# A change to a kernel

A Trainium2 kernel in Tile for eight cores. Each change is traced through the code before it is run; then its result is given, and at the end why.

## The inputs

From the reference program:

~~~python
D_MODEL = 1024
BATCH = 1
SEQ = 256
DEPTH = 2
N_HEADS = 8
HEAD_DIM = 64
V_HEAD_DIM = 2 * HEAD_DIM
ATTN_QK_W = N_HEADS * 2 * HEAD_DIM
ATTN_V_W = N_HEADS * V_HEAD_DIM
Q_BLOCK = 128
CONV_W = 1024
CONV_K = 3
NUM_BUCKETS = 32
MAX_DISTANCE = 128
FF_DENSE = 2816
N_EXPERTS = 8
TOP_K = 2
FF_EXPERT = 3584
RMS_EPS = 1e-6
IN_W = 2 * ATTN_QK_W + ATTN_V_W + 3 * CONV_W + 2 * D_MODEL
N_DENSE_LAYERS = (DEPTH + 1) // 2
N_MOE_LAYERS = DEPTH // 2
kernel_name = "hybrid_diffattn_shortconv_moe_trunk"
_drawn_inputs = setup_float32
def setup_float32(seed: int = 0) -> dict:
    key = jax.random.key(0)
    ks = jax.random.split(key, 17)
    f32 = jnp.float32
    nrm = lambda k, shape, s: (jax.random.normal(k, shape, f32) * s)
    x = jax.random.normal(ks[0], (BATCH, SEQ, D_MODEL), f32)
    rel_bias = nrm(ks[1], (NUM_BUCKETS, N_HEADS), 0.5)
    mix_norm_g = 1.0 + nrm(ks[2], (DEPTH, D_MODEL), 0.02)
    w_in = nrm(ks[3], (DEPTH, D_MODEL, IN_W), D_MODEL ** -0.5)
    lam_qk = nrm(ks[4], (DEPTH, 4, HEAD_DIM), 0.1)
    subln_g = 1.0 + nrm(ks[5], (DEPTH, V_HEAD_DIM), 0.02)
    conv_w = nrm(ks[6], (DEPTH, CONV_K, CONV_W), CONV_K ** -0.5)
    w_o_attn = nrm(ks[7], (DEPTH, ATTN_V_W, D_MODEL), ATTN_V_W ** -0.5)
    w_o_conv = nrm(ks[8], (DEPTH, CONV_W, D_MODEL), CONV_W ** -0.5)
    w_o = nrm(ks[9], (DEPTH, D_MODEL, D_MODEL), D_MODEL ** -0.5)
    ffn_norm_g = 1.0 + nrm(ks[10], (DEPTH, D_MODEL), 0.02)
    dense_w_gate_up = nrm(ks[11], (N_DENSE_LAYERS, D_MODEL, 2 * FF_DENSE), D_MODEL ** -0.5)
    dense_w_down = nrm(ks[12], (N_DENSE_LAYERS, FF_DENSE, D_MODEL), FF_DENSE ** -0.5)
    router_w = nrm(ks[13], (N_MOE_LAYERS, D_MODEL, N_EXPERTS), D_MODEL ** -0.5)
    expert_w_gate_up = nrm(ks[14], (N_MOE_LAYERS, N_EXPERTS, D_MODEL, 2 * FF_EXPERT), D_MODEL ** -0.5)
    expert_w_down = nrm(ks[15], (N_MOE_LAYERS, N_EXPERTS, FF_EXPERT, D_MODEL), FF_EXPERT ** -0.5)
    final_norm_g = 1.0 + nrm(ks[16], (D_MODEL,), 0.02)
    return {"x": x, "rel_bias": rel_bias, "mix_norm_g": mix_norm_g, "w_in": w_in,
            "lam_qk": lam_qk, "subln_g": subln_g, "conv_w": conv_w,
            "w_o_attn": w_o_attn, "w_o_conv": w_o_conv, "w_o": w_o,
            "ffn_norm_g": ffn_norm_g, "dense_w_gate_up": dense_w_gate_up,
            "dense_w_down": dense_w_down, "router_w": router_w,
            "expert_w_gate_up": expert_w_gate_up, "expert_w_down": expert_w_down,
            "final_norm_g": final_norm_g}
def setup_float32(seed=0):
    import zlib
    import numpy as np
    out = dict(_drawn_inputs(seed))
    spreads = {}
    factors = {}
    for name, (base, spread) in spreads.items():
        noise = np.random.default_rng([zlib.crc32(name.encode()), seed]).standard_normal(out[name].shape)
        drawn = base * np.exp(spread * noise) if base else spread * noise
        out[name] = __import__('jax').numpy.asarray(drawn.astype(out[name].dtype))
    for name, factor in factors.items():
        out[name] = (out[name] * factor).astype(out[name].dtype)
    return out
def setup_inputs():
    return {k: jnp.asarray(v).astype(jnp.bfloat16) for k, v in setup_float32(0).items()}
~~~

## The kernel

This version passes the check below. Parts that the changes do not touch are left out, as marked.

~~~python
import math
import numpy as np
import ml_dtypes
import concourse.bass as bass
import concourse.tile as tile
from concourse import mybir
BF = mybir.dt.bfloat16
F32 = mybir.dt.float32
H = mybir.dt.float16
I32 = mybir.dt.int32
U32 = mybir.dt.uint32
ALU = mybir.AluOpType
ACT = mybir.ActivationFunctionType
AX = mybir.AxisListType
CORES = ("core_a", "core_b", "hbm")
GROUPS = [list(range(8))]
EPS = 1e-6
FFD = 352
NCH = 14
CAP = 96
# ... lines 21 to 41 left out
def _consts():
    oh = np.zeros((33, 384), np.float32)
    for j in range(384):
        d = 255 - j
        if d >= 0:
            oh[_bucket(d), j] = 8.0
        else:
            oh[32, j] = -1e30
    return oh.astype(ml_dtypes.bfloat16)
def kernel(tc, ins, outs):
    nc = tc.nc
    out = outs[0]
    V, S, P, T = nc.vector, nc.scalar, nc.gpsimd, nc.tensor
# ... lines 55 to 67 left out
    es = ExitStack()
    with es:
        cp = es.enter_context(tc.sbuf_pool(name="cp", bufs=1))
        wp = es.enter_context(tc.sbuf_pool(name="wp", bufs=1))
        ring = es.enter_context(tc.sbuf_pool(name="ring", bufs=NRING))
        wk = es.enter_context(tc.sbuf_pool(name="wk", bufs=1))
        acc = es.enter_context(tc.psum_pool(name="acc", bufs=4))
# ... lines 75 to 82 stand in the diff
            if len(hist) >= OUTSTANDING:
                tc.add_manual_dep(
                    ins_.ins, hist[-OUTSTANDING].ins.name,
                    mybir.DependencyInfo(mybir.DependencyClass.Sync, mybir.DependencyReason.DATA),
                    reason="bounded load queue")
            hist.append(ins_)
            return ins_
        def pk(ap):
            return ap.rearrange("(p k) c -> p k c", k=8)
# ... lines 92 to 99 stand in the diff
            last = {}
            for i in list(nc.cur_bb.bb.instructions):
                if getattr(i, 'engine', None) not in (mybir.EngineType.PE, mybir.EngineType.DVE, mybir.EngineType.Activation):
                    continue
                p = last.get(i.engine)
                if p is not None:
                    tc.add_manual_dep(i, p.name, mybir.DependencyInfo(
                        mybir.DependencyClass.NoSync, mybir.DependencyReason.DATA), reason="program order")
# ... lines 108 to 113 stand in the diff
                T.matmul(wps[:], lhsT=wsrc[:, 0:128], rhs=wsrc[:], start=True, stop=True)
        warm(7)
        xt = cp.tile([128, 2, 1024], BF, name="xt")
# ... lines 117 to 134 stand in the diff
        V.memset(onesf[:], 1.0)
        w_in = {}
        def load_win(l):
            src = pk(ins["w_in"][l])
            for k in range(8):
                t = wtile()
                bulk(t[:], src[:, k, :])
                w_in[l, k] = t
        wo = {}
        def load_wo(l):
            for nm in ("w_o_conv", "w_o_attn", "w_o"):
                t = wtile()
                t3 = t[:].rearrange("p (k c) -> p k c", k=8)
# ... lines 148 to 153 stand in the diff
        gsrc = pk(ins["dense_w_gate_up"][0]).rearrange("p k (t c) -> p k t c", t=2)
        wgu = []
        for k in range(8):
            t = wtile()
            t3 = t[:, 0:2 * FFD].rearrange("p (t c) -> p t c", t=2)
            bulk(t3, gsrc[:, k, :, bass.ds(pid_sp * FFD, FFD)])
            wgu.append(t3)
        wdn = []
        dsrc = ins["dense_w_down"][0]
        for j in range(3):
# ... lines 164 to 166 left out
            wdn.append(t)
        iof = cp.tile([128, 264], F32, name="iof")
        nc.sync.dma_start(iof[:], iod[:, :])
        iota1, iota8, identf = iof[:, 0:128], iof[:, 128:136], iof[:, 136:264]
        gfb = cp.tile([128, 128], BF, name="gfb")
        nc.sync.dma_start(gfb[:], ins["final_norm_g"][:].unsqueeze(0).to_broadcast([128, 128]))
        wrt = cp.tile([128, 8, 8], BF, name="wrt")
        nc.sync.dma_start(wrt[:], pk(ins["router_w"][0]))
        load_win(1)
        load_wo(1)
        g32 = cp.tile([128, 4, 8], F32, name="g32")
        V.tensor_copy(g32[:], gsm[:])
        xT, xss = [], []
        for h in range(2):
            ps = aux.tile([128, 8, 128], BF, name="xtp", tag="aux")
            xv = xt[:, h, :].rearrange("t (p k) -> t k p", k=8)
            for k in range(8):
                T.transpose(ps[:, k, :], xv[:, k, :], identb)
            t = wk.tile([128, 8, 128], H, name=f"xa{h}", tag=f"xa{h}")
            for i in range(2):
# ... lines 187 to 192 stand in the diff
            xss.append(ss)
        def rb_(name, shape):
            return cp.tile(shape, H, name=name)
        zr = [rb_(f"zr{h}", [128, 8, 128]) for h in range(2)]
        cr = [rb_(f"cr{h}", [128, 8, 128]) for h in range(2)]
        ar = [rb_(f"ar{h}", [128, 8, 128]) for h in range(2)]
        mr = [rb_(f"mr{h}", [128, 8, 128]) for h in range(2)]
        pr = [rb_(f"pr{h}", [128, 8, 128]) for h in range(2)]
        fr = cp.tile([128, 8, 132], F32, name="fr")
        x1r = [[rb_(f"x1r{i}{h}", [128, 8, 128]) for h in range(2)] for i in range(2)]
        yr = x1r[1][0]
        shared = [t[:] for t in (*zr, *cr, *ar, *mr, *pr, fr, *x1r[0], *x1r[1])]
# ... lines 205 to 215 left out
        A2A = "R p S f -> S p R f"
        REMAP = "R (a b) f -> S (R a) b f"
        def sig(o, e):
            S.activation(e, e, ACT.Ln, bias=1.0)
            S.activation(o, e, ACT.Exp, scale=-1.0)
        def sq_of(xa, h):
            sq = wk.tile([128, 8, 128], H, name="sq", tag=f"sq{h}")
            V.tensor_tensor(sq[:], xa[:], xa[:], ALU.mult)
            return sq
        def rs_of(sq, h):
            ps = aux.tile([128, 128], F32, name="ssp", tag="aux")
            for k in range(8):
                T.matmul(ps[:], lhsT=ones, rhs=sq[:, k, :], start=(k == 0), stop=(k == 7))
            r = wk.tile([128, 128], F32, name="rs", tag=f"rs{h}")
            rsq(r[:], ps[:], 1.0 / 1024)
            return r
        qz = []
        for h in range(2):
            t = cp.tile([128, 2, 128], H, name=f"qz{h}")
            P.memset(t[:], 0.0)
            qz.append(t)
        def z_mm(pss, l, xa, h, k, m, first):
            T.matmul(pss[m // 4][:, m % 4, :], lhsT=w_in[l, k][:, m * 128:(m + 1) * 128], rhs=xa[h][:, k, :],
                     start=first, stop=(k == 7), skip_group_check=True)
        def z_out(pss, r, h):
            zs = wk.tile([128, 8, 128], H, name=f"zs{h}", tag=f"zs{h}")
            for i in range(2):
                V.tensor_tensor(zs[:, 4 * i:4 * i + 4, :], pss[i][:], r[:].unsqueeze(1).to_broadcast([128, 4, 128]), ALU.mult)
            xchg(zr[h][:], zs[:], A2A, a2a=True)
        st = {}
        def conv(l, h):
# ... lines 247 to 263 stand in the diff
            S.activation(g[:], zr[h][:, 6:8, :], ACT.Exp, scale=-1.0)
            sig(g[:], g[:])
            st[f"tg{h}"] = g
        def vt(h):
            ps = aux.tile([128, 128], H, name="vps", tag="aux")
            T.transpose(ps[:], zr[h][:, 2, :], ident)
            v = wk.tile([128, 128], H, name=f"v{h}", tag=f"v{h}")
            S.activation(v[:], ps[:], ACT.Copy)
            st[f"v{h}"] = v
        def at1(l, h):
            nk = 128 * (h + 1)
            sp = acc.tile([128, 2, 256], F32, name="sp", tag="acc")
            for m in range(2):
                T.matmul(sp[:, m, :nk], lhsT=ident, rhs=bias[:, 256 - nk:256], start=(m == 0), stop=False, skip_group_check=True)
            for m in range(2):
                V.tensor_copy(qz[h][64 * m:64 * m + 64, m, :], zr[h][64 * m:64 * m + 64, 0, :])
            for m in range(2):
                for kb in range(h + 1):
                    T.matmul(sp[:, m, kb * 128:(kb + 1) * 128], lhsT=qz[h][:, m, :],
                             rhs=zr[kb][:, 1, :], start=False, stop=True, skip_group_check=True)
            nmx = wk.tile([128, 2], F32, name="nmx", tag=f"nmx{h}")
            V.tensor_reduce(nmx[:], sp[:, :, :nk], AX.X, ALU.max)
            V.tensor_scalar(nmx[:], nmx[:], -0.125, None, ALU.mult)
            st["sp", h], st["nmx", h] = sp, nmx
        def at2(l, h):
            nk = 128 * (h + 1)
            sp, nmx = st["sp", h], st["nmx", h]
            pe = wk.tile([128, 2, 256], F32, name="pe", tag=f"pe{h}")
            sm = wk.tile([128, 2], F32, name="sm", tag=f"sm{h}")
            for m in (1, 0):
                S.activation(pe[:, m, :nk], sp[:, m, :nk], ACT.Exp, bias=nmx[:, m:m + 1], scale=0.125, accum_out=sm[:, m:m + 1])
            st["pe", h], st["sm", h] = pe, sm
        def at3(l, h):
            nk = 128 * (h + 1)
            pe, sm = st["pe", h], st["sm", h]
            rc = wk.tile([128, 2], F32, name="rc", tag=f"rc{h}")
            V.reciprocal(rc[:, 1:2], sm[:, 1:2])
            V.scalar_tensor_tensor(rc[:, 0:1], rc[:, 1:2], nlam[:, l:l + 1], sm[:, 0:1], ALU.mult, ALU.mult)
            w = wk.tile([128, 256], H, name="wd", tag=f"wd{h}")
            V.scalar_tensor_tensor(w[:, :nk], pe[:, 1, :nk], rc[:, 0:1], pe[:, 0, :nk], ALU.mult, ALU.add)
            wtp = aux.tile([128, 2, 128], H, name="wtp", tag="aux")
            for kb in range(h + 1):
                T.transpose(wtp[:, kb, :], w[:, kb * 128:(kb + 1) * 128], ident)
            wT = wk.tile([128, 2, 128], H, name="wT", tag=f"wT{h}")
            V.tensor_copy(wT[:, :h + 1, :], wtp[:, :h + 1, :])
# ... lines 309 to 314 stand in the diff
            V.tensor_scalar(dg[:], ident, e0[:], None, ALU.mult)
            osq = wk.tile([128, 128], H, name="osq", tag=f"osq{h}")
            S.activation(osq[:], op[:, 0, :], ACT.Square)
# ... lines 318 to 324 stand in the diff
            S.activation(orr[:], oss[:], ACT.Ln, scale=1.0 / 128)
            S.activation(orr[:], orr[:], ACT.Exp, scale=-0.5)
            a = wk.tile([128, 128], H, name=f"a{h}", tag=f"a{h}")
            V.scalar_tensor_tensor(a[:], op[:, 0, :], smf[:, 6 + l:7 + l], orr[:], ALU.mult, ALU.mult)
            xchg(ar[h][:], a[:], REMAP, sizes={"b": 8})
        def oconv_mm(l, h):
            cps = aux.tile([128, 128], F32, name="cps", tag="aux")
            for k in range(8):
                T.matmul(cps[:], lhsT=wo["w_o_conv", l][:, k, :], rhs=cr[h][:, k, :], start=(k == 0), stop=(k == 7))
            st["cps", h] = cps
        def oconv_v(h):
            mc = wk.tile([128, 128], F32, name=f"mc{h}", tag=f"mc{h}")
            V.tensor_tensor(mc[:], st["cps", h][:], st[f"tg{h}"][:, 1, :], ALU.mult)
            st["mc", h] = mc
        def oattn(l, h):
# ... lines 340 to 345 stand in the diff
            V.tensor_tensor(mb[:], ma[:], st["mc", h][:], ALU.add)
            xchg(mr[h][:], mb[:], REMAP, sizes={"b": 8})
        def add_res(ps, h, dst, nm):
            xb = wk.tile([128, 128], H, name=f"xb{h}", tag=f"xb{h}")
            V.tensor_tensor(xb[:], ps[:], xres[h][:], ALU.add)
            xchg(dst[h][:], xb[:], REMAP, sizes={"b": 8})
            xn = cp.tile([128, 128], F32, name=f"{nm}{h}")
            V.tensor_tensor(xn[:], ps[:], xres[h][:], ALU.add)
            xres[h] = xn
        def oproj(l, h, dst):
            ops = aux.tile([128, 128], F32, name="ops", tag="aux")
            for k in range(8):
                T.matmul(ops[:], lhsT=wo["w_o", l][:, k, :], rhs=mr[h][:, k, :], start=(k == 0), stop=(k == 7))
            add_res(ops, h, dst, f"xn{l}")
        def fold_gu(ks):
            for k in ks:
                f = wgu[k].bitcast(H)
                V.tensor_scalar(f, wgu[k], g32[:, 2, k:k + 1], None, ALU.mult)
                wgu[k] = f
        def fold_in(ks):
            for k in ks:
                f = w_in[1, k][:].bitcast(H)
# ... lines 368 to 403 stand in the diff
            sq = sq_of(xa[h], h)
            gps = []
            for j in range(3):
                n = min(128, FFD - 128 * j)
                gp = acc.tile([128, 2, 256], F32, name="gp", tag="acc")
                gps.append(gp)
                for t in range(2):
                    for k in range(8):
                        T.matmul(gp[:n, t, :128], lhsT=wgu[k][:, t, 128 * j:128 * j + n], rhs=xa[h][:, k, :],
                                 start=(k == 0), stop=(k == 7), skip_group_check=True)
                if j == 0:
                    r = rs_of(sq, h)
            return gps, r
        def ffn_act(gps, r, h):
            hid = wk.tile([128, 3, 128], H, name=f"hid{h}", tag=f"hid{h}")
            ths, t1s = [], []
            for j in range(3):
                n = min(128, FFD - 128 * j)
                gs = wk.tile([128, 2, 128], F32, name="gs", tag=("pe0", "pe1", "gs2")[j])
                V.tensor_tensor(gs[:n], gps[j][:n, :, :128], r[:n].unsqueeze(1).to_broadcast([n, 2, 128]), ALU.mult)
                th = wk.tile([128, 128], F32, name="th", tag=f"th{j}")
                S.activation(th[:n], gs[:n, 0, :], ACT.Exp, scale=-1.0)
                sig(th[:n], th[:n])
                t1 = wk.tile([128, 128], F32, name="t1", tag=f"t1{j}")
                V.tensor_tensor(t1[:n], gs[:n, 0, :], gs[:n, 1, :], ALU.mult)
                ths.append(th)
                t1s.append(t1)
            for j in range(3):
                n = min(128, FFD - 128 * j)
                V.tensor_tensor(hid[:n, j, :], t1s[j][:n], ths[j][:n], ALU.mult)
            return hid
        def ffn_down(hid, h):
            pb = wk.tile([128, 8, 128], H, name=f"pb{h}", tag=f"zs{h}")
            dps = [acc.tile([128, 4, 128], F32, name="dps", tag="acc") for _ in range(2)]
            for j in range(3):
                n = min(128, FFD - 128 * j)
                for m in range(8):
                    T.matmul(dps[m // 4][:, m % 4, :], lhsT=wdn[j][:n, m * 128:m * 128 + 128], rhs=hid[:n, j, :],
                             start=(j == 0 and m % 4 == 0), stop=(j == 2), skip_group_check=True)
            V.tensor_copy(pb[:, 0:4, :], dps[0][:])
            S.activation(pb[:, 4:8, :], dps[1][:], ACT.Copy)
            xchg(pr[h][:], pb[:], A2A, a2a=True)
        def ffn_sum(h, dst):
            sps = aux.tile([128, 128], F32, name="sps", tag="aux")
            for k in range(8):
# ... lines 449 to 456 stand in the diff
        S.dma_start(smr[:, 0:6].rearrange("p (a b) -> p a b", a=6), ins["conv_w"][:, :, :].rearrange("l k (c o) -> c (l k) o", o=1))
        S.dma_start(smr[:, 6:8].rearrange("p (a b) -> p a b", a=2), ins["subln_g"][:, :].rearrange("l (c o) -> c l o", o=1))
        r0 = []
        dgx = []
        for h in range(2):
            d = wk.tile([128, 128], F32, name="dgx", tag=f"dgx{h}")
            V.tensor_scalar(d[:], ident, xss[h][:], None, ALU.mult)
            dgx.append(d)
        smf = cp.tile([128, 8], F32, name="smf")
        V.tensor_copy(smf[:], smr[:, 0:8])
        for l in range(2):
            V.tensor_scalar(smf[:, 6 + l:7 + l], smf[:, 6 + l:7 + l], 1.0 - lam_init[l], None, ALU.mult)
# ... lines 469 to 473 left out
        V.tensor_reduce(lsm[:], lpr[:].rearrange("p a b c -> p (a b) c"), AX.X, ALU.add)
        lex = cp.tile([1, 4], F32, name="lex")
        S.activation(lex[:], lsm[:], ACT.Exp)
        lam1 = cp.tile([1, 2], F32, name="lam1")
        for l in range(2):
            V.tensor_tensor(lam1[:, l:l + 1], lex[:, 2 * l + 1:2 * l + 2], lex[:, 2 * l:2 * l + 1], ALU.subtract)
            V.tensor_scalar(lam1[:, l:l + 1], lam1[:, l:l + 1], -lam_init[l], None, ALU.add)
        onef = cp.tile([1, 128], F32, name="onef")
        V.memset(onef[:], 1.0)
        for k, zh in ((0, 0), (1, 0), (0, 1), (2, 0), (3, 0), (1, 1), (4, 0), (2, 1),
                      (5, 0), (6, 0), (3, 1), (7, 0), (4, 1), (5, 1), (6, 1), (7, 1)):
            for m in range(8):
                z_mm(zp[zh], 0, xT, zh, k, m, k == 0 and m % 4 == 0)
            if (k, zh) == (3, 0):
                for h in range(2):
                    ps = aux.tile([128, 128], F32, name="ssp", tag="aux")
                    T.matmul(ps[:], lhsT=onesf[:], rhs=dgx[h][:], start=True, stop=True)
# ... lines 491 to 506 stand in the diff
                nlam = cp.tile([128, 2], F32, name="nlam")
                V.tensor_copy(nlam[:], lps[:, 0:2])
            if (k, zh) in ((7, 0), (7, 1)):
                z_out(zp[zh], r0[zh], zh)
        xres = []
        for h in range(2):
            ps = aux.tile([128, 128], BF, name="xrp", tag="aux")
            T.transpose(ps[:], xr[:, h, :], identb)
            t = cp.tile([128, 128], F32, name=f"xres{h}")
            V.tensor_copy(t[:], ps[:])
            xres.append(t)
        mix_a(0)
# ... lines 519 to 532 stand in the diff
            for m in range(8):
                for k in range(8):
                    z_mm(pss, 1, x1r[1], h, k, m, k == 0)
                if m == 1:
                    r = rs_of(sq, h)
# ... lines 538 to 544 stand in the diff
        def wr_prep(i):
            if i == 0:
# ... lines 547 to 552 stand in the diff
        egu = pk(ins["expert_w_gate_up"][0, 0])
        edn = ins["expert_w_down"][0, 0].rearrange("(c j p) d -> c p j d", j=2, p=128)
        def load_chunk(c):
            g_, u_, d_ = [], [], []
            for hf in range(2):
                for lst, off in ((g_, 0), (u_, 3584)):
                    t = wtile()
                    t3 = t[:].rearrange("p (k c) -> p k c", k=4)
                    bulk(t3, egu[:, 4 * hf:4 * hf + 4, off + 256 * c:off + 256 * c + 256])
                    lst.append(t3)
            for hf in range(2):
                t = wtile()
                bulk(t[:], edn[c][:, hf, :])
                d_.append(t)
            return g_, u_, d_
        for c in range(NCH):
            g_, u_, d_ = load_chunk(c)
# ... lines 570 to 575 stand in the diff
            lg = aux.tile([128, 16], F32, name="lg", tag="aux")
            for k in range(8):
                T.matmul(lg[:], lhsT=xa[h][:, k, :], rhs=wr2[:, k, :], start=(k == 0), stop=(k == 7))
            tp = acc.tile([128, 8, 128], H, name="tp", tag="acc")
            for k in range(8):
                T.transpose(tp[:, k, :], xa[h][:, k, :], ident)
            l0 = wk.tile([128, 8], F32, name="l0", tag="l0")
            V.tensor_copy(l0[:], lg[:, 8:16])
            lo = wk.tile([128, 8], F32, name="lo", tag="lo")
            V.tensor_tensor(lo[:], lg[:, 0:8], l0[:], ALU.add)
            mx = wk.tile([128, 8], F32, name="mx", tag=f"mx{h}")
            mi = wk.tile([128, 8], U32, name="mi", tag="mi")
            V.max_with_indices(mx[:], mi[:], lo[:])
            ix = wk.tile([128, 2], F32, name="ix", tag=f"ix{h}")
            V.tensor_copy(ix[:], mi[:, 0:2])
            s2 = wk.tile([128, 8], F32, name="s2", tag=f"s2{h}")
            V.tensor_scalar(s2[:], iota8, ix[:, 1:2], None, ALU.is_equal)
# ... lines 593 to 607 stand in the diff
            T.matmul(pp[:], lhsT=utri, rhs=sl[:], start=(h == 0), stop=True)
            p1 = cp.tile([128, 8], F32, name=f"pos{h}")
            V.scalar_tensor_tensor(p1[:], pp[:], 1.0, sl[:], ALU.add, ALU.mult)
            pos1.append(p1)
# ... lines 612 to 625 stand in the diff
            for k in range(4):
# ... lines 627 to 636 stand in the diff
            mx, (ix, s2), rt = mxs[h], ixs[h], rts[h]
            df = wk.tile([128, 1], F32, name="df", tag="df")
            V.tensor_tensor(df[:], mx[:, 0:1], mx[:, 1:2], ALU.subtract)
            V.tensor_tensor(df[:], df[:], rt[:], ALU.mult)
            th = wk.tile([128, 1], F32, name="gth", tag="gth")
            S.activation(th[:], df[:], ACT.Exp, scale=-1.0)
            gg = wk.tile([128, 2], F32, name="gg", tag="gg")
            V.tensor_scalar(gg[:, 0:1], th[:], 1.0, None, ALU.add)
            V.reciprocal(gg[:, 0:1], gg[:, 0:1])
            V.tensor_tensor(gg[:, 1:2], th[:], gg[:, 0:1], ALU.mult)
# ... lines 647 to 649 left out
            V.tensor_scalar(c1[:], iota8, ix[:, 0:1], gg[:, 0:1], ALU.is_equal, ALU.mult)
            V.tensor_tensor(c[:], c[:], c1[:], ALU.add)
            cw.append(c)
        sds = []
        def st_v(h, e0):
            for e in range(4):
                d = wk.tile([128, CAP], H, name="sd", tag="sd", bufs=4)
                V.tensor_scalar(d[:], iota1[:, :CAP], pos1[h][:, e0 + e:e0 + e + 1], cw[h][:, e0 + e:e0 + e + 1], ALU.is_equal, ALU.mult)
                sds.append(d)
        def st_t(h, e0):
            tp = aux.tile([128, 4, 128], H, name="stp", tag="aux")
            for e in range(4):
                T.transpose(tp[:CAP, e, :], sds.pop(0)[:], ident)
            S.activation(ST[:CAP, h, e0:e0 + 4, :], tp[:CAP], ACT.Copy)
        def xtok(h):
            ps = aux.tile([128, 128], F32, name="xkp", tag="aux")
            T.transpose(ps[:], xres[h][:], identf)
            t = cp.tile([128, 128], F32, name=f"xtk{h}")
            V.tensor_copy(t[:], ps[:])
            xtk.append(t)
# ... lines 670 to 672 left out
        def count():
            ps = aux.tile([128, 8], F32, name="cnt", tag="aux")
            for h in range(2):
                T.matmul(ps[:], lhsT=ones, rhs=sel[h][:], start=(h == 0), stop=(h == 1))
            mxc = wk.tile([128, 1], F32, name="mxc", tag="mxc")
            V.tensor_reduce(mxc[:], ps[:], AX.X, ALU.max)
            V.tensor_scalar(flag[:], mxc[0:1, :], float(CAP), None, ALU.is_gt)
        def fill(c):
# ... lines 681 to 691 left out
            elif c == 11:
                V.memset(fs[:, 130:132], 0.0)
                for h in range(2):
                    w_ = cp.tile([128, 2], F32, name=f"ow{h}")
                    V.tensor_copy(w_[:, 0:1], pos1[h][:, bass.ds(pid_v, 1)])
                    V.tensor_copy(w_[:, 1:2], cw[h][:, bass.ds(pid_v, 1)])
                    V.tensor_scalar(w_[:, 0:1], w_[:, 0:1], float(CAP), w_[:, 1:2], ALU.is_gt, ALU.mult)
                    ow.append(w_)
        yps = [aux.tile([128, 512], F32, name=f"yp{i}", tag="aux") for i in range(2)]
        hids = {}
        def down(c):
            for jj in range(2):
                for i in range(2):
                    T.matmul(yps[i][:CAP], lhsT=hids[c][:, jj, :], rhs=wd[c][jj][:, 512 * i:512 * i + 512],
                             start=(c == 0 and jj == 0), stop=(c == NCH - 1 and jj == 1))
        for c in range(NCH):
            gp = acc.tile([128, 2, 2, 128], F32, name="gp", tag="acc")
            for t, w in ((0, wg), (1, wu)):
                for jj in range(2):
                    for k in range(8):
                        T.matmul(gp[:, t, jj, :CAP], lhsT=w[c][k // 4][:, k % 4, jj * 128:jj * 128 + 128], rhs=he[:, k, :],
                                 start=(k == 0), stop=(k == 7), skip_group_check=True)
            th = wk.tile([128, 2, CAP], F32, name="eth", tag=f"pe{c % 2}")
            S.activation(th[:], gp[:, 0, :, :CAP], ACT.Exp, scale=-1.0)
            sig(th[:], th[:])
            t1 = wk.tile([128, 2, CAP], F32, name="et1", tag=f"sq{c % 2}")
            V.tensor_tensor(t1[:], th[:], gp[:, 0, :, :CAP], ALU.mult)
            hd = wk.tile([128, 2, CAP], H, name="hd", tag="hd", bufs=4)
            V.tensor_tensor(hd[:], t1[:], gp[:, 1, :, :CAP], ALU.mult)
            hids[c] = hd
            if c >= 2:
                down(c - 2)
# ... lines 724 to 729 stand in the diff
        xchg(yr[:CAP], ys[:CAP], A2A, a2a=True)
# ... lines 731 to 737 stand in the diff
                t = wk.tile([128, 8, 128], H, name="hx", tag=f"xa{h}")
                V.tensor_tensor(t[:], xa[h][:], r[:].unsqueeze(1).to_broadcast([128, 8, 128]), ALU.mult)
                V.tensor_tensor(t[:], t[:], g32[:, 3, :].unsqueeze(2).to_broadcast([128, 8, 128]), ALU.mult)
                hx.append(t)
            yo = [[acc.tile([128, 512], F32, name="yo", tag="acc") for _ in range(2)] for _ in range(2)]
            for c in range(NCH):
                (g_, u_, d_) = load_chunk(c)
                for jj in range(2):
                    gp = aux.tile([128, 2, 256], F32, name="go", tag="aux")
                    for t, w in ((0, g_), (1, u_)):
                        for h in range(2):
                            for k in range(8):
                                T.matmul(gp[:, t, 128 * h:128 * h + 128], lhsT=w[k // 4][:, k % 4, jj * 128:jj * 128 + 128],
                                         rhs=hx[h][:, k, :], start=(k == 0), stop=(k == 7), skip_group_check=True)
                    th = wk.tile([128, 256], F32, name="oth", tag="pe0")
                    S.activation(th[:], gp[:, 0, :], ACT.Exp, scale=-1.0)
                    sig(th[:], th[:])
                    V.tensor_tensor(th[:], th[:], gp[:, 0, :], ALU.mult)
                    hd = wk.tile([128, 2, 128], H, name="ohd", tag="hd", bufs=4)
                    V.tensor_tensor(hd[:].rearrange("p a b -> p (a b)"), th[:], gp[:, 1, :], ALU.mult)
                    for h in range(2):
                        for i in range(2):
                            T.matmul(yo[h][i][:], lhsT=hd[:, h, :], rhs=d_[jj][:, 512 * i:512 * i + 512],
                                     start=(c == 0 and jj == 0), stop=(c == NCH - 1 and jj == 1))
            for h in range(2):
                yw = wk.tile([128, 8, 128], H, name="yw", tag=f"sq{h}")
# ... lines 764 to 767 left out
            for h in range(2):
                ps = aux.tile([128, 128], F32, name="ops2", tag="aux")
                for k in range(8):
                    T.matmul(ps[:], lhsT=ident, rhs=pr[h][:, k, :], start=(k == 0), stop=(k == 7))
                V.tensor_tensor(xtk[h][:], ps[:], xtk[h][:], ALU.add)
        for h in range(2):
            ps = acc.tile([128, 128], F32, name="fps", tag="acc")
            for e in range(8):
                T.matmul(ps[:], lhsT=ST[:CAP, h, e, :], rhs=yr[:CAP, e, :], start=(e == 0), stop=(e == 7))
            xf = wk.tile([128, 128], F32, name="xf", tag=f"xf{h}")
            V.tensor_tensor(xf[:], ps[:], xtk[h][:], ALU.add)
            V.tensor_tensor(fs[:, 64 * h:64 * h + 64].bitcast(H), xf[:], gfb[:], ALU.mult)
            junk = wk.tile([128, 128], H, name="junk", tag="junk")
# ... lines 781 to 792 stand in the diff
~~~

## The check

Each version is built for the chip and then run in the instruction-level simulator with its race detector on. The run must end, and the outputs must be finite and agree with the reference within bounds. A version can fail by a data race, a semaphore race, a deadlock, NaN or inf, wrong values, a read of memory that it has not written, or a refusal by the build. The simulator fills memory that was never written with NaN and refuses most reads of bytes that still belong to an earlier tile. Tile gives a tile its slot at its first write; tiles of one tag take their slots in the order in which the code first writes them, while other ready work may be reordered; a deadlock over slots is found when the kernel is built. The race detector takes semaphore waits and drains, with what follows from them, as order. Queue order serves between TensorE's matmuls and transposes, except in the row-tile case below; on another engine it does not order a compute instruction's write after an earlier compute instruction's read, whatever the distance. It also counts as data races, when nothing orders them, two engines on one PSUM bank and 32-partition quadrant, reads included; two matmuls from different row tiles of one tiling mode into one bank and quadrant; and two Pool instructions in which different Q7 cores both read or both write the same 16 partitions, the cores being counted from each operand's start partition. A wait on an engine's compute instruction covers its earlier compute instructions. Most reads of SBUF or PSUM bytes last written under another tensor's name are refused, padding included.

## Change 1, to the kernel above

~~~diff
--- before.py
+++ after.py
@@ -75,8 +75,6 @@
         aux = es.enter_context(tc.psum_pool(name="aux", bufs=3))
         dum = es.enter_context(tc.psum_pool(name="dum", bufs=1))
         dp = es.enter_context(tc.tile_pool(name="dp", bufs=1, space=bass.MemoryType.DRAM))
-        pid_sp = nc.sync.partition_id()
-        pid_v = V.partition_id()
         hist = []
         def bulk(o, i):
             ins_ = nc.sync.dma_start(o, i)
@@ -92,8 +90,6 @@
         def rsq(o, i, scale):
             S.activation(o, i, ACT.Ln, scale=scale, bias=epst[:i.shape[0]])
             S.activation(o, o, ACT.Exp, scale=-0.5)
-        epst = cp.tile([128, 1], F32, name="epst")
-        V.memset(epst[:], EPS)
         def wtile():
             return ring.tile([128, 1024], BF, name="wt", tag="wt")
         def pin():
@@ -108,6 +104,8 @@
                 last[i.engine] = i
         wsrc = cp.tile([128, 512], H, name="wsrc")
         V.memset(wsrc[:], 0.5)
+        epst = cp.tile([128, 1], F32, name="epst")
+        V.memset(epst[:], EPS)
         wps = dum.tile([128, 512], F32, name="wps")
         def warm(n):
             for _ in range(n):
@@ -117,18 +115,18 @@
         xsrc = ins["x"][0].rearrange("(h p) d -> p h d", p=128)
         for h in range(2):
             bulk(xt[:, h, :], xsrc[:, h, :])
+        gsm = cp.tile([128, 4, 8], BF, name="gsm")
         cst = cp.tile([128, 384], H, name="cst")
         S.dma_start(cst[:], cdram[:, 0:384])
         ident, ones, utri = cst[:, 0:128], cst[:, 128:256], cst[:, 256:384]
-        gsm = cp.tile([128, 4, 8], BF, name="gsm")
         S.dma_start(gsm[:, 0:2, :], ins["mix_norm_g"].rearrange("l (p k) -> p l k", k=8))
-        S.dma_start(gsm[:, 2:4, :], ins["ffn_norm_g"].rearrange("l (p k) -> p l k", k=8))
-        S.preload_act_table_set("natural_log_exp_and_others")
         rb = cp.tile([33, 1], BF, name="rb")
         V.memset(rb[:], 1.0)
         S.dma_start(rb[0:32, :], ins["rel_bias"][:, :])
         oh = cp.tile([33, 384], BF, name="oh")
         S.dma_start(oh[:], ohd[:, :])
+        S.dma_start(gsm[:, 2:4, :], ins["ffn_norm_g"].rearrange("l (p k) -> p l k", k=8))
+        S.preload_act_table_set("natural_log_exp_and_others")
         identb = cp.tile([128, 128], BF, name="identb")
         V.tensor_copy(identb[:], ident)
         onesf = cp.tile([128, 128], F32, name="onesf")
@@ -148,6 +146,7 @@
                 bulk(t3, pk(ins[nm][l]))
                 wo[nm, l] = t3
         load_win(0)
+        pid_sp = nc.sync.partition_id()
         xr = cp.tile([128, 2, 128], BF, name="xr")
         nc.sync.dma_start(xr[:], xsrc[:, :, bass.ds(pid_sp * 128, 128)])
         load_wo(0)
@@ -187,6 +186,18 @@
                 V.tensor_tensor(t[:, 4 * i:4 * i + 4, :], ps[:, 4 * i:4 * i + 4, :],
                                 g32[:, 0, 4 * i:4 * i + 4].unsqueeze(2).to_broadcast([128, 4, 128]), ALU.mult)
             xT.append(t)
+            if h == 0:
+                rbb = cp.tile([33, 128], BF, name="rbb")
+                V.tensor_copy(rbb[:], rb[:].to_broadcast([33, 128]))
+                bps = aux.tile([128, 512], F32, name="bps", tag="aux")
+                T.matmul(bps[:, :384], lhsT=rbb[:], rhs=oh[:], start=True, stop=True)
+                brow = cp.tile([128, 384], BF, name="brow")
+                V.tensor_copy(brow[:], bps[:, :384])
+                bdr = dp.tile([128, 384], BF, name="bdr")
+                nc.sync.dma_start(bdr[:, :], brow[:])
+                bias = cp.tile([128, 256], BF, name="bias")
+                skew = bdr[:, :].flatten()[127:127 + 128 * 383].rearrange("(p c) -> p c", c=383)[:, 0:256]
+                nc.sync.dma_start(bias[:], skew)
             ss = wk.tile([128, 1], F32, name=f"xss{h}")
             jk = wk.tile([128, 1024], H, name="xsq", tag="sq0")
             S.activation(jk[:], xt[:, h, :], ACT.Square, accum_out=ss[:])
@@ -247,17 +258,20 @@
             z = zr[h]
             u = wk.tile([128, 130], F32, name=f"u{h}", tag=f"u{h}")
             if h == 0:
-                V.memset(u[:, 0:2], 0.0)
+                P.memset(u[:, 0:2], 0.0)
             else:
-                V.tensor_copy(u[:, 0:2], st["u0"][:, 128:130])
-            V.tensor_tensor(u[:, 2:130], z[:, 3, :], z[:, 5, :], ALU.mult)
+                P.tensor_copy(u[:, 0:2], st["u0"][:, 128:130])
+            P.tensor_tensor(u[:, 2:130], z[:, 3, :], z[:, 5, :], ALU.mult)
             st[f"u{h}"] = u
             y = wk.tile([128, 128], F32, name=f"cy{h}", tag=f"cy{h}")
-            V.tensor_scalar(y[:], u[:, 2:130], smf[:, 3 * l + 2:3 * l + 3], None, ALU.mult)
-            V.scalar_tensor_tensor(y[:], u[:, 1:129], smf[:, 3 * l + 1:3 * l + 2], y[:], ALU.mult, ALU.add)
-            V.scalar_tensor_tensor(y[:], u[:, 0:128], smf[:, 3 * l:3 * l + 1], y[:], ALU.mult, ALU.add)
+            y1 = wk.tile([128, 128], F32, name=f"cz{h}", tag=f"cz{h}")
+            P.tensor_scalar(y[:], u[:, 2:130], smf[:, 3 * l + 2:3 * l + 3], None, ALU.mult)
+            P.tensor_scalar(y1[:], u[:, 1:129], smf[:, 3 * l + 1:3 * l + 2], None, ALU.mult)
+            P.tensor_tensor(y[:], y[:], y1[:], ALU.add)
+            P.tensor_scalar(y1[:], u[:, 0:128], smf[:, 3 * l:3 * l + 1], None, ALU.mult)
+            P.tensor_tensor(y[:], y[:], y1[:], ALU.add)
             cs = wk.tile([128, 128], H, name=f"cs{h}", tag=f"cs{h}")
-            V.tensor_tensor(cs[:], y[:], z[:, 4, :], ALU.mult)
+            P.tensor_tensor(cs[:], y[:], z[:, 4, :], ALU.mult)
             xchg(cr[h][:], cs[:], REMAP, sizes={"b": 8})
         def gates(h):
             g = wk.tile([128, 2, 128], F32, name=f"tg{h}", tag=f"tg{h}")
@@ -309,6 +323,9 @@
             op = acc.tile([128, 2, 128], F32, name="op", tag="acc")
             for kb in range(h + 1):
                 T.matmul(op[:, 0, :], lhsT=st[f"v{kb}"][:], rhs=wT[:, kb, :], start=(kb == 0), stop=(kb == h))
+            st["op", h] = op
+        def at3b(h):
+            sm, op = st["sm", h], st["op", h]
             e0 = wk.tile([128, 1], F32, name="e0", tag=f"e0{h}")
             V.scalar_tensor_tensor(e0[:], sm[:, 0:1], 128 * EPS, sm[:, 0:1], ALU.mult, ALU.mult)
             dg = wk.tile([128, 128], H, name="dg", tag=f"dg{h}")
@@ -318,7 +335,7 @@
             oss = aux.tile([128, 128], F32, name="oss", tag="aux")
             T.matmul(oss[:], lhsT=ones, rhs=dg[:], start=True, stop=False)
             T.matmul(oss[:], lhsT=ones, rhs=osq[:], start=False, stop=True)
-            st["op", h], st["oss", h] = op, oss
+            st["oss", h] = oss
         def at4(l, h):
             op, oss = st["op", h], st["oss", h]
             orr = wk.tile([128, 128], F32, name="orr", tag=f"orr{h}")
@@ -340,6 +357,9 @@
             aps = aux.tile([128, 128], F32, name="aps", tag="aux")
             for k in range(8):
                 T.matmul(aps[:], lhsT=wo["w_o_attn", l][:, k, :], rhs=ar[h][:, k, :], start=(k == 0), stop=(k == 7))
+            st["aps", h] = aps
+        def oattn_v(l, h):
+            aps = st["aps", h]
             ma = wk.tile([128, 128], F32, name=f"ma{h}", tag=f"ma{h}")
             V.tensor_tensor(ma[:], aps[:], st[f"tg{h}"][:, 0, :], ALU.mult)
             mb = wk.tile([128, 128], H, name=f"mb{h}", tag=f"mb{h}")
@@ -368,36 +388,39 @@
                 V.tensor_scalar(f, w_in[1, k][:], g32[:, 1, k:k + 1], None, ALU.mult)
                 w_in[1, k] = f
         def mix_a(l):
+            conv(l, 0)
             at1(l, 0)
             at2(l, 0)
             vt(0)
             if l == 0:
-                warm(5)
-            conv(l, 0)
+                warm(3)
         def mix_b(l, fill=lambda i: None):
             at3(l, 0)
             at1(l, 1)
+            conv(l, 1)
+            at3b(0)
+            at2(l, 1)
             at4(l, 0)
-            at2(l, 1)
             vt(1)
-            warm(2)
-            conv(l, 1)
             gates(0)
-            oconv_mm(l, 0)
             warm(2)
             at3(l, 1)
+            oconv_mm(l, 0)
+            at3b(1)
             oconv_v(0)
+            oattn(l, 0)
             at4(l, 1)
-            oattn(l, 0)
+            oattn_v(l, 0)
             gates(1)
             oconv_mm(l, 1)
             oconv_v(1)
             fill(0)
-            warm(4)
+            warm(3)
             oattn(l, 1)
+            oattn_v(l, 1)
             fill(1)
             oproj(l, 0, x1r[0])
-            warm(5)
+            warm(4)
             oproj(l, 1, x1r[0])
             warm(4)
         def ffn_up(xa, h):
@@ -449,8 +472,6 @@
                 T.matmul(sps[:], lhsT=ident, rhs=pr[h][:, k, :], start=(k == 0), stop=(k == 7))
             add_res(sps, h, dst, "xf")
         zp = [[acc.tile([128, 4, 128], F32, name=f"zp{i}", tag="acc") for i in range(2)] for _ in range(2)]
-        rbb = cp.tile([33, 128], BF, name="rbb")
-        V.tensor_copy(rbb[:], rb[:].to_broadcast([33, 128]))
         lqb = cp.tile([1, 2, 4, 64], BF, name="lqb")
         S.dma_start(lqb[:], ins["lam_qk"][:, :, :].unsqueeze(0))
         smr = cp.tile([128, 16], BF, name="smr")
@@ -491,16 +512,6 @@
                     r = wk.tile([128, 128], F32, name="rs", tag=f"rs{h}")
                     rsq(r[:], ps[:], 1.0 / 1024)
                     r0.append(r)
-            if (k, zh) == (4, 0):
-                bps = aux.tile([128, 512], F32, name="bps", tag="aux")
-                T.matmul(bps[:, :384], lhsT=rbb[:], rhs=oh[:], start=True, stop=True)
-                brow = cp.tile([128, 384], BF, name="brow")
-                V.tensor_copy(brow[:], bps[:, :384])
-                bdr = dp.tile([128, 384], BF, name="bdr")
-                nc.sync.dma_start(bdr[:, :], brow[:])
-                bias = cp.tile([128, 256], BF, name="bias")
-                skew = bdr[:, :].flatten()[127:127 + 128 * 383].rearrange("(p c) -> p c", c=383)[:, 0:256]
-                nc.sync.dma_start(bias[:], skew)
             if (k, zh) == (5, 0):
                 lps = aux.tile([128, 512], F32, name="lps", tag="aux")
                 T.matmul(lps[:, 0:2], lhsT=onef[:], rhs=lam1[:], start=True, stop=True)
@@ -519,14 +530,15 @@
         mix_b(0, lambda i: fold_gu(range(4)) if i == 0 else fold_gu(range(4, 8)))
         g0 = ffn_up(x1r[0], 0)
         hid0 = ffn_act(*g0, 0)
-        fold_in(range(0, 3))
+        g1 = ffn_up(x1r[0], 1)
         ffn_down(hid0, 0)
-        g1 = ffn_up(x1r[0], 1)
         hid1 = ffn_act(*g1, 1)
+        ffn_down(hid1, 1)
         ffn_sum(0, x1r[1])
-        ffn_down(hid1, 1)
-        warm(4)
-        fold_in(range(3, 8))
+        fold_in(range(0, 4))
+        warm(2)
+        ffn_sum(1, x1r[1])
+        fold_in(range(4, 8))
         def z1(h, mid=None):
             sq = sq_of(x1r[1][h], h)
             pss = [acc.tile([128, 4, 128], F32, name=f"zp{i}", tag="acc") for i in range(2)]
@@ -538,7 +550,7 @@
                 if m == 3 and mid:
                     mid()
             z_out(pss, r, h)
-        z1(0, lambda: ffn_sum(1, x1r[1]))
+        z1(0)
         z1(1, lambda: mix_a(1))
         wrf = cp.tile([128, 8, 8], F32, name="wrf")
         wr2 = cp.tile([128, 8, 16], BF, name="wr2")
@@ -547,6 +559,7 @@
                 V.tensor_tensor(wrf[:], wrt[:], g32[:, 3, :].unsqueeze(2).to_broadcast([128, 8, 8]), ALU.mult)
                 V.tensor_copy(wr2[:, :, 0:8], wrf[:])
                 V.tensor_tensor(wr2[:, :, 8:16], wrf[:], wr2[:, :, 0:8], ALU.subtract)
+                st["pid"] = V.partition_id()
         mix_b(1, wr_prep)
         xa = x1r[0]
         wg, wu, wd = [], [], []
@@ -570,6 +583,7 @@
             wg.append(g_)
             wu.append(u_)
             wd.append(d_)
+        pid_v = st["pid"]
         htok, sel, cw, pos1, D = [], [], [], [], []
         lgs, tps, mxs, ixs, rts = [], [], [], [], []
         for h in range(2):
@@ -593,15 +607,17 @@
             sl = cp.tile([128, 8], H, name=f"sel{h}")
             V.scalar_tensor_tensor(sl[:], iota8, ix[:, 0:1], s2[:], ALU.is_equal, ALU.add)
             sel.append(sl)
-            ss = wk.tile([128, 1], F32, name="tss", tag="tss")
-            jk = wk.tile([128, 1024], H, name="tsq", tag="sq0")
+            ht = cp.tile([128, 8, 128], H, name=f"ht{h}")
+            if h == 0:
+                S.activation(ht[:, 0:4, :], tp[:, 0:4, :], ACT.Copy)
+            ss = wk.tile([128, 1], F32, name="tss", tag=f"tss{h}")
+            jk = wk.tile([128, 1024], H, name="tsq", tag=f"sq{h}")
             S.activation(jk[:], tp[:].rearrange("p a b -> p (a b)"), ACT.Square, accum_out=ss[:])
             rt = wk.tile([128, 1], F32, name="rt", tag=f"rt{h}")
             rsq(rt[:], ss[:], 1.0 / 1024)
-            ht = cp.tile([128, 8, 128], H, name=f"ht{h}")
-            S.activation(ht[:, 0:4, :], tp[:, 0:4, :], ACT.Copy, scale=rt[:])
-            if h == 0:
-                S.activation(ht[:, 4:8, :], tp[:, 4:8, :], ACT.Copy, scale=rt[:])
+            if h == 1:
+                S.activation(ht[:, 0:4, :], tp[:, 0:4, :], ACT.Copy)
+            V.tensor_copy(ht[:, 4:8, :], tp[:, 4:8, :])
             pp = aux.tile([128, 8], F32, name="pp", tag="aux")
             if h == 1:
                 T.matmul(pp[:], lhsT=ones, rhs=sel[0][:], start=True, stop=False)
@@ -612,14 +628,13 @@
             pe_ = wk.tile([128, 1], F32, name="pe_", tag="pe_")
             V.tensor_copy(pe_[:], p1[:, bass.ds(pid_v, 1)])
             d = cp.tile([128, CAP], H, name=f"D{h}")
-            V.tensor_scalar(d[:], iota1[:, :CAP], pe_[:], None, ALU.is_equal)
+            V.tensor_scalar(d[:], iota1[:, :CAP], pe_[:], rt[:], ALU.is_equal, ALU.mult)
             D.append(d)
-            if h == 1:
-                V.tensor_scalar(ht[:, 4:8, :], tp[:, 4:8, :], rt[:], None, ALU.mult)
             htok.append(ht)
             mxs.append(mx)
             ixs.append((ix, s2))
             rts.append(rt)
+            warm(2)
         he = cp.tile([128, 8, CAP], H, name="he")
         for i in range(2):
             gps = acc.tile([128, 4, 128], F32, name="gps", tag="acc")
@@ -627,10 +642,11 @@
                 for h in range(2):
                     T.matmul(gps[:, k, :CAP], lhsT=htok[h][:, 4 * i + k, :], rhs=D[h][:], start=(h == 0), stop=(h == 1), skip_group_check=True)
             if i == 0:
-                for k in range(4):
-                    S.activation(he[:, k, :], gps[:, k, :CAP], ACT.Copy, scale=g32[:, 3, k:k + 1])
+                V.tensor_tensor(he[:, 0:4, :], gps[:, :, :CAP], g32[:, 3, 0:4].unsqueeze(2).to_broadcast([128, 4, CAP]), ALU.mult)
             else:
-                V.tensor_tensor(he[:, 4:8, :], gps[:, :, :CAP], g32[:, 3, 4:8].unsqueeze(2).to_broadcast([128, 4, CAP]), ALU.mult)
+                for k in range(2):
+                    S.activation(he[:, 4 + k, :], gps[:, k, :CAP], ACT.Copy, scale=g32[:, 3, 4 + k:5 + k])
+                V.tensor_tensor(he[:, 6:8, :], gps[:, 2:4, :CAP], g32[:, 3, 6:8].unsqueeze(2).to_broadcast([128, 2, CAP]), ALU.mult)
         ST = cp.tile([128, 2, 8, 128], H, name="ST")
         xtk = []
         def gates2(h):
@@ -724,6 +740,7 @@
             fill(c)
         down(NCH - 2)
         down(NCH - 1)
+        warm(8)
         ys = wk.tile([128, 8, 128], H, name="ys", tag="zs0")
         V.tensor_copy(ys[:CAP, 0:4, :], yps[0][:CAP].rearrange("p (a b) -> p a b", a=4))
         S.activation(ys[:CAP, 4:8, :], yps[1][:CAP].rearrange("p (a b) -> p a b", a=4), ACT.Copy)
@@ -731,7 +748,7 @@
         pin()
         del hist[:]
         over = nc.values_load(flag[0:1, 0:1], min_val=0, max_val=1)
-        with tc.If(over > 0):
+        with tc.If(over > 0, preferred_fallthrough_block=False):
             hx = []
             for h in range(2):
                 r = rs_of(sq_of(xa[h], h), h)
@@ -781,12 +798,12 @@
             S.activation(junk[:], xf[:], ACT.Square, accum_out=fs[:, 128 + h:129 + h])
         xchg(fr[:], fs[:], "R p f -> S p R f")
         odst = out[0].rearrange("(h p) (r f) -> h p r f", p=128, f=128)
+        ss = wk.tile([128, 2], F32, name="fss", tag="fss")
+        V.tensor_reduce(ss[:], fr[:, :, 128:130].rearrange("p r h -> p h r"), AX.X, ALU.add)
+        rr = wk.tile([128, 2], F32, name="frr", tag="frr")
+        rsq(rr[:], ss[:], 1.0 / 1024)
         for h in range(2):
-            ss = wk.tile([128, 1], F32, name="fss", tag=f"fss{h}")
-            V.tensor_reduce(ss[:], fr[:, :, 128 + h], AX.X, ALU.add)
-            rr = wk.tile([128, 1], F32, name="frr", tag=f"frr{h}")
-            rsq(rr[:], ss[:], 1.0 / 1024)
             ob = wk.tile([128, 8, 128], BF, name="ob", tag=f"zs{h}")
-            V.tensor_scalar(ob[:], fr[:, :, 64 * h:64 * h + 64].bitcast(H), rr[:], None, ALU.mult)
-            nc.sync.dma_start(odst[h], ob[:])
+            V.tensor_scalar(ob[:], fr[:, :, 64 * h:64 * h + 64].bitcast(H), rr[:, h:h + 1], None, ALU.mult)
+            (nc.sync if h == 0 else S).dma_start(odst[h], ob[:])
         pin()
~~~

### Trace

1. The hunks, in order.
 - `pid_sp` and `pid_v` move later. `epst` follows `wsrc`; `gsm` DMAs on the Activation queue are reordered.
 - The bias build (`rbb`, `bps` in `aux`, `brow`, `bdr`, `bias`) moves into the `h == 0` trip of the transpose loop.
 - `conv` goes from Vector to Pool, with a new `y1` (tag `cz{h}`, [128,128] F32).
 - `at3` splits into `at3` and `at3b`; `oattn` splits off `oattn_v`; `mix_a` and `mix_b` are reordered (`acc`, `aux`, `dum`).
 - The FFN sequence becomes up0, act0, up1, down0, act1, down1, with `ffn_sum` and `fold_in` after (`acc`).
 - `z1(0)` loses its mid callback.
 - Router: `ht` is unscaled, `rt` moves into `D`; `tss{h}` and `sq{h}` tags; `he` split; `warm` calls.
 - Tail: an `If` option, `fss`/`frr` merged to [128,2], second output DMA on the Activation queue.

2. Early moves. Does `epst` get written before `rsq` reads it? `V.memset(epst[:], EPS)` precedes every `rsq` call. `pid_sp` is set after `load_win(0)` and first used by `xr`, which follows; `wgu` loads come later still. `pid_v = st["pid"]` is read after `mix_b(1, wr_prep)`, and `fill(0)` inside `mix_b` sets it. All names are bound in time.

3. Bias build. `rb` and `oh` are loaded before the loop. `bps` takes one `aux` slot after the `xtp` of h=0; its reader `V.tensor_copy(brow[:], bps[:, :384])` follows at once. The skew window ends at 127 + 128·383 = 49151, inside 128·384 = 49152. `bdr` write and read are both DRAM tile accesses that Tile tracks. In bounds and ordered.

4. Conv on Pool. Are the operands legal? `zr`, `u`, `smf`, `y`, `y1`, `cs` all lie in SBUF; no PSUM operand occurs. Each spans 128 partitions from 0, so each Q7 core keeps its own 16 partitions from one instruction to the next. `u[:, 0:2]` at h=1 reads `st["u0"]`, written by the h=0 call earlier in the code. `y1` is written by the first `tensor_scalar` into it before any read. The space cost is 2 × 512 bytes per partition; small.

5. `mix_b` slots. `acc` holds 4 tiles. At `at3(l,0)`: `sp0` has been read by `at2`, `op0` is written, then `at1(l,1)` writes `sp1`. `at2(l,1)` reads `sp1`, `at4(l,0)` reads `op0`, and then `at3(l,1)` writes `op1`. At most `sp0`, `op0`, `sp1`, `op1` are concerned: four. For `aux` (3 slots): `oss0` is last read by `at4(l,0)`; then `vps`, `wtp`, `cps0`, `oss1`, `aps0`. When `aps0` is first written, `vps` and `wtp` have earlier readers, `cps0` is read by the preceding `oconv_v(0)`, and only `oss1` awaits `at4(l,1)`. Three slots suffice.

6. FFN order. What orders the engines there? `pin()` walks the block's instructions for PE, DVE and Activation, and adds for each consecutive pair on an engine a `NoSync` edge with `reason="program order"`. The first printed call is before `over = nc.values_load(...)`, so it covers the whole FFN part. Vector instructions are therefore not free to overtake one another there.

7. Slot count through it. `acc` has `bufs=4`; call the slots a, b, c, d. `ffn_up(x1r[0], 0)` writes three `gp` tiles, [128,2,256] F32, 2 KiB, one bank each: a, b, c. `ffn_act(*g0, 0)` reads each with `V.tensor_tensor(gs[:n], gps[j]...`, so all three become free. `ffn_up(x1r[0], 1)` writes three more: d, a, b, say. Their only readers are the `gs` instructions of `ffn_act(*g1, 1)`.
 `ffn_down(hid0, 0)` now comes before that act. It makes two `dps` tiles of tag `acc`. At j=0, m=0 `dps[0]` is first written and takes c, the one slot left. At j=0, m=4 `dps[1]` is first written and no slot is free: d, a, b hold g1's `gp` tiles.

8. Can a g1 tile be freed in time? The first release needs `gs` for j=0 of `ffn_act(*g1, 1)` on Vector. Before it in Vector order stands `V.tensor_copy(pb[:, 0:4, :], dps[0][:])` from `ffn_down(hid0, 0)`. That copy needs the complete `dps[0]`, whose last matmul is j=2, m=3. In PE order that matmul follows j=0, m=4, the one waiting for a slot. So: `dps[1]` first write → g1 `gs` → `pb` copy → `dps[0]` at j=2, m=3 → `dps[1]` first write. A cycle.

9. Is there a fifth place? The `psum_pool` calls give 4 + 3 + 1 buffers, the 8 banks of 2 KiB per partition that the Trainium skill's PSUM page states, and `dps` has tag `acc`, not `aux`. Could reordering break the cycle? Without the pins, `gs` of g1 could run early, as its inputs are ready; the program-order edge on Vector forbids it. In the old order, `ffn_down(hid0, 0)` ran with no g1 tiles alive, and its two `dps` were read before act1; five tiles never waited on each other.

10. Remaining places. `ffn_down(hid1, 1)` follows act1, so it would be served. `z1(1, mix_a)` holds two `pss` and one `sp`: three. In the router, the unscaled `ht` times a `D` scaled by `rt` equals the old product, `rt` being per token on the partitions of both operands. `he` slices 0:4, 4, 5, 6:8 cover all eight. `rr[:, h:h + 1]` is a [128,1] scalar. Nothing here is met earlier than the cycle.

11. Weighing. The FFN cycle depends on slot count and pinned order alone, so no schedule avoids it if the edges bind. The forecast is a slot deadlock found when the kernel is built, with no other fault seen before it.

Verdict before the run: it deadlocks (chance of passing: 6 in 100).

### Result

The version deadlocked.

~~~text
concourse.bass_interp.DeadlockException: Deadlock detected!
Tile dps_876 (needed by I-881, InstMatmult from kernel.py::464) is waiting for a slot of tag 'acc' of pool 'acc' (bufs=4); all of that tag's slots are held by dps_875, gp_811, gp_840, gp_857.
Tile wt_1474 (needed by I-1475, InstDMACopy from kernel.py::80) is waiting for a slot of tag 'wt' (without tag= or offset=, a tile's tag is its name) of pool 'ring' (bufs=48); all of that tag's slots are held by wt_1406, wt_1408, wt_1410, wt_1412, wt_1414, wt_1416, wt_1418, wt_1420, wt_1422, wt_1424, wt_1426, wt_1428, wt_1430, wt_1432, wt_1434, wt_1436, wt_1438, wt_1440, wt_1442, wt_1444, wt_1446, wt_1448, wt_1450, wt_1452, wt_1454, wt_1456, wt_1458, wt_1460, wt_1462, wt_1464, wt_1466, wt_1468, wt_1470, wt_1472, wt_189, wt_191, wt_193, wt_201, wt_203, wt_205, wt_207, wt_209, wt_211, wt_213, wt [cut]
If the tiles on a line above must be live at the same time, raise bufs= for their tag or give some of them another tag.
Core 0, ins I-882, InstMatmult from kernel.py::464 deadlocked waiting for instruction I-881, InstMatmult from kernel.py::464 to start in instruction I-882
Core 0, ins I-883, InstMatmult from kernel.py::464 deadlocked waiting for instruction I-882, InstMatmult from kernel.py::464 to start in instruction I-883
Core 0, ins I-887, InstMatmult from kernel.py::464 deadlocked waiting for instruction I-885, InstMatmult from kernels/tile_own_6
~~~

## Trying a fix

Steps 7 and 8 found this fault. `dps_876` is the second `dps` of `ffn_down(hid0, 0)`; `dps_875` and `gp_811`, `gp_840`, `gp_857` hold all four `acc` slots. The `gs` reads in `ffn_act(*g1, 1)` must precede it. Moving `ffn_down` there keeps `ffn_up` for half 1 early.

~~~diff
--- before.py
+++ after.py
@@ -532,6 +532,6 @@
         hid0 = ffn_act(*g0, 0)
         g1 = ffn_up(x1r[0], 1)
+        hid1 = ffn_act(*g1, 1)
         ffn_down(hid0, 0)
-        hid1 = ffn_act(*g1, 1)
         ffn_down(hid1, 1)
         ffn_sum(0, x1r[1])
~~~

The first `dps` takes the slot left beside three `gp` tiles, and the second takes one freed by `gs` reads that now come earlier in Vector order. The second pair of `dps` then takes slots whose readers also precede it. `hid0` and `hid1` have separate tags, and no buffer is added, so space is unchanged. The remaining risk is a fault hidden so far, in the Pool convolution, the exchanges or the router. Chance of passing: 77 in 100.

The patched version passed the check.

The run confirms that the slot cycle was the only fault the check saw, though the patched version was not run on a chip. The patch cures it, but queues the copies and exchange of `pb0` behind all of half 1's activation, an overlap given up. "The `gs` reads in `ffn_act(*g1, 1)` must precede it" asks too much: one freed `gp` slot would serve the second `dps`. Another place is `ffn_down(hid0, 0)` before `g1 = ffn_up(x1r[0], 1)`.

## Why change 1 failed

A tile may wait for a slot only if the last use of some holder can run without that tile. Here the slot count comes from `bufs=4` and the reader's place from the program-order edges of `pin()`. Before change 1, `ffn_down(hid0, 0)` ran before `g1` existed, so every earlier `gp` tile had already been read by instructions in front of it. The `wt` line is likely a consequence.

On a chip. The build stops while the instructions are being ordered, so no program exists and nothing reaches a chip.

The trace in hindsight. The forecast was right. Steps 7 and 8 decided it by the count and the closed cycle. Recounted: 127 + 128·383 = 49151, 4 + 3 + 1 = 8 banks, 2 × 512 bytes. The doubt in step 9, whether reordering could break the cycle, is settled by the deadlock. That first run did not test the Pool convolution or the router of steps 4 and 10, since the build stopped earlier. The patched version leaves those lines untouched and passed as a whole, so no second fault showed.

To carry over. When a change moves the first writes of tiles ahead of another user of the same tag, count the tiles still in use at each first write against `bufs`. If every slot is held, check that the last use of at least one holder depends on that write neither through data nor through a fixed order on an engine.
